# A change to a kernel

A Trainium2 kernel in Tile. Each change is traced through the code before it is run; then its result is given, and at the end why.

## The inputs

From the reference program:

~~~python
D_MODEL = 1024
BATCH = 1
SEQ = 2048
DEPTH = 1
HEAD_DIM = 64
ATTN_WIDTH = D_MODEL // 2
CONV_WIDTH = D_MODEL // 4
POOL_WIDTH = D_MODEL // 4
MIX_WIDTH = ATTN_WIDTH + CONV_WIDTH + POOL_WIDTH
N_Q_HEADS = ATTN_WIDTH // HEAD_DIM
N_KV_HEADS = 2
KV_WIDTH = N_KV_HEADS * HEAD_DIM
CONV_K = 3
POOL_WINDOWS = (2, 4, 8, 16)
POOL_GROUP = POOL_WIDTH // len(POOL_WINDOWS)
IN_WIDTH = ATTN_WIDTH + 2 * KV_WIDTH + 3 * CONV_WIDTH + POOL_WIDTH
D_FF = 4 * D_MODEL
WINDOW = 128
BLOCK = 128
N_BUCKETS = 32
MAX_DISTANCE = 128
EPS = 1e-6
NEG = -1e30
kernel_name = "hymba_style_conv_swa_pool_hybrid"
_drawn_inputs = setup_inputs
def setup_inputs(seed: int = 0) -> dict:
    key = jax.random.key(seed)
    ks = jax.random.split(key, 14)
    f32 = jnp.float32
    nrm = lambda k, shape, s: jax.random.normal(k, shape, f32) * s
    return {
        "x": nrm(ks[0], (BATCH, SEQ, D_MODEL), 1.0),
        "norm1": 1.0 + nrm(ks[1], (DEPTH, D_MODEL), 0.02),
        "w_in": nrm(ks[2], (DEPTH, D_MODEL, IN_WIDTH), D_MODEL ** -0.5),
        "conv_w": nrm(ks[3], (DEPTH, CONV_K, CONV_WIDTH), CONV_K ** -0.5),
        "sinks": nrm(ks[4], (DEPTH, N_Q_HEADS), 0.5),
        "pool_w": nrm(ks[5], (DEPTH, len(POOL_WINDOWS), POOL_GROUP, POOL_GROUP), POOL_GROUP ** -0.5),
        "pool_scale": 1.0 + nrm(ks[6], (DEPTH, POOL_WIDTH), 0.02),
        "w_out": nrm(ks[7], (DEPTH, MIX_WIDTH, D_MODEL), MIX_WIDTH ** -0.5),
        "norm2": 1.0 + nrm(ks[8], (DEPTH, D_MODEL), 0.02),
        "w1": nrm(ks[9], (DEPTH, D_MODEL, D_FF), D_MODEL ** -0.5),
        "w2": nrm(ks[10], (DEPTH, D_FF, D_MODEL), D_FF ** -0.5),
        "rel_bias": nrm(ks[11], (N_BUCKETS, N_Q_HEADS), 0.2),
        "final_norm": 1.0 + nrm(ks[12], (D_MODEL,), 0.02),
    }
def setup_inputs(seed=0):
    import zlib
    import numpy as np
    out = dict(_drawn_inputs(seed))
    spreads = {}
    factors = {'norm1': 3.039,
     'sinks': 64.0,
     'pool_scale': 30.387,
     'norm2': 13.27,
     'rel_bias': 3.468,
     'final_norm': 8.313}
    for name, (base, spread) in spreads.items():
        noise = np.random.default_rng([zlib.crc32(name.encode()), seed]).standard_normal(out[name].shape)
        drawn = base * np.exp(spread * noise) if base else spread * noise
        out[name] = __import__('jax').numpy.asarray(drawn.astype(out[name].dtype))
    for name, factor in factors.items():
        out[name] = (out[name] * factor).astype(out[name].dtype)
    return out
~~~

## The kernel

This version passes the check below. Parts that the changes do not touch are left out, as marked.

~~~python
import math
from contextlib import ExitStack
import numpy as np
import concourse.bass as bass
import concourse.tile as tile
from concourse import mybir
from concourse._compat import with_exitstack
from concourse.masks import make_identity
F32 = mybir.dt.float32
F32R = mybir.dt.float32r
I32 = mybir.dt.int32
AF = mybir.ActivationFunctionType
ALU = mybir.AluOpType
AX = mybir.AxisListType
PSUM = bass.MemoryType.PSUM
DRAM = bass.MemoryType.DRAM
P = 128
D = 1024
KC = D // P
S = 2048
T = 512
NB = S // T
HD = 64
NH = 8
NKV = 2
DFF = 4096
NBUCKET = 32
MAXDIST = 128
WINDOW = 128
EPS = 1e-6
NEG = -1e30
POOL_WINDOWS = (2, 4, 8, 16)
ELEN = 384
OPS = ("B11", "T2", "B21", "T3", "T1", "T4", "B22")
OPS2 = ("B11", "T1", "T2", "T3", "B22", "B21", "T4")
WITH = {"B11": "A11", "B21": "A12", "T2": "S2", "T3": "S3", "T1": "S1", "B22": "S4", "T4": "A22"}
PG1, PG2, PGF = 0, 8, 16
PCW = 24
PPS = 30
PIW = 32
PIC = 34
PSK = PIC + 32
NPAR = PSK + NH
IN_ORDER = (4, 0, 1, 5, 2, 3, 12, 13, 8, 10, 6, 9, 11, 7)
HC = KC // 2
TM, TH = 2 * T, T
NP = S // TM
NQ = DFF // P // 2
RING, LEAD = 6, 5
ON_DVE = ((2, 5), (5,))
SUM_POOL = ("S1", "S2")
FIRST = ((0, 1, 2), (0, 3, 4), (3, 5, 6), (5, 7, 8))
NEARLY = 5
NTAKE = 4
LAST_DVE = range(28, 44, 2)
NKEEP = NQ - RING
def f32(ap):
    return ap.bitcast(F32)
@with_exitstack
def tile_trunk(
    ctx: ExitStack,
    tc: tile.TileContext,
    xT: bass.AP,
    win: bass.AP,
    wout: bass.AP,
    w1: bass.AP,
    w2: bass.AP,
    par: bass.AP,
    rel: bass.AP,
    oneh: bass.AP,
    pw: bass.AP,
    outT: bass.AP,
):
    nc = tc.nc
    pe, act, dve, gp, sp = nc.tensor, nc.scalar, nc.vector, nc.gpsimd, nc.sync
    cst = ctx.enter_context(tc.tile_pool(name="cst", bufs=1, side="left"))
    wp = ctx.enter_context(tc.tile_pool(name="wp", bufs=2, side="left"))
    dr = ctx.enter_context(tc.tile_pool(name="dr", bufs=1, space=DRAM))
    def opened(name, **kw):
        st = ExitStack()
        return st.enter_context(tc.tile_pool(name=name, reuse_waits="tile", **kw)), st
    raw_src, plan, late = [], [], []
    def plan_load(src):
        raw_src.append(src)
        return len(raw_src) - 1
    def halves(t):
        return t[:, : HC * P], t[:, HC * P :]
    for b in range(NB):
        for t in [win[c] for c in IN_ORDER] + [wout[c] for c in range(KC)]:
            plan += [(plan_load(h), None) for h in halves(t)]
    N1 = len(plan)
    ssum, on_dve = {}, {N1 - N1 // NB + i for i in LAST_DVE}
    def groups(p):
        return [[0, 1]] + [[q] for q in range(2, NQ)] if p else [[q] for q in range(NQ)]
    def plan_group(p, qs):
        if p:
            for i, o in enumerate(OPS):
                for q in qs:
                    n = WITH[o]
                    a = {"A11": w1[2 * q][:, : HC * P], "A12": w1[2 * q][:, HC * P :],
                         "A21": w1[2 * q + 1][:, : HC * P], "A22": w1[2 * q + 1][:, HC * P :]}
                    if i in ON_DVE[p]:
                        on_dve.add(len(plan))
                    plan.append((plan_load(a[n] if n in a else ssum[q, n]), None))
            return
        q = qs[0]
        a = dict(zip(("A11", "A12", "A21", "A22"), halves(w1[2 * q]) + halves(w1[2 * q + 1])))
        on_dve.update(len(plan) + i for i in ON_DVE[p])
        at = {n: plan_load(a[n]) for n in ("A11", "A21", "A22", "A12")}
        at["last"] = WITH[OPS[-1]]
        for o in OPS:
            if WITH[o][0] == "S":
                ssum[q, WITH[o]] = dr.tile([P, HC * P], F32, name=f"ss_{q}_{o}")
            plan.append((at, (q, WITH[o])))
    def plan_second(q, n):
        a = {"A11": w2[q, 0, 0], "A12": w2[q, 0, 1], "A21": w2[q, 1, 0], "A22": w2[q, 1, 1]}
        if n in a:
            plan.append((plan_load(a[n]), None))
            return
        x, y, op = {
# ... lines 121 to 123 left out
        if n in ("S1", "S2"):
            ssum[q, "2" + n] = dr.tile([P, HC * P], F32, name=f"st_{q}_{n}")
        r = [plan_load(a[m] if m in a else ssum[q, "2" + m]) for m in (x, y)]
        plan.append((r, (op, ssum.get((q, "2" + n)))))
    for p in range(NP):
        for qs in groups(p):
            plan_group(p, qs)
    N2 = len(plan)
    for o in OPS2:
        for q in range(NQ):
            plan_second(q, WITH[o])
    last_use = {}
    for j, (r, what) in enumerate(plan):
        if what is None:
            last_use[r] = j
        elif j >= N2:
            last_use.update({m: j for m in r})
        else:
# ... lines 142 to 146 left out
    NRAW = 6
    pT = pZ = None
    def w_load():
        i = len(raws)
        if i == len(raw_src):
            return False
        if len(ring) < NRAW or last_use[ring[-NRAW]] < len(parts):
            t = wp.tile([P, HC * P], F32, tag="raw", name=f"wr{i}", bufs=NRAW)
            sp.dma_start(t, raw_src[i])
            raws.append(t)
            ring.append(i)
            return True
        return False
    def raw(i):
        while len(raws) <= i:
            assert w_load()
        return raws[i]
    def w_sum(name, a, b, op, out=None):
        t = wp.tile([P, HC * P], F32, tag="ws", name=f"{name}_{len(parts)}", bufs=4) if out is None else out
        (gp if name in SUM_POOL else dve).tensor_tensor(out=t, in0=a, in1=b, op=op)
        sums[name] = t
    def w_src(j, r, what):
        if what is None:
            return raw(r)
        if j >= N2:
            op, keep = what
            a, b = [raw(m) for m in r]
            t = wp.tile([P, HC * P], F32, tag="ws", name=f"s2_{j}", bufs=4)
            gp.tensor_tensor(out=t, in0=a, in1=b, op=op)
            if keep is not None:
                late.append(lambda: sp.dma_start(keep, t))
            return t
        key, n = what
        if n[0] == "A":
            return raw(r[n])
        if not sums:
            a11, a21, a22 = [raw(r[f"A{i}"]) for i in (11, 21, 22)]
            w_sum("S1", a21, a22, ALU.add)
            w_sum("S2", sums["S1"], a11, ALU.subtract)
            w_sum("S3", a11, a21, ALU.subtract, a21)
        if n == "S4":
# ... lines 188 to 191 left out
    def w_split(eng=None):
        j = len(parts)
        r, what = plan[j]
        src = w_src(j, r, what).rearrange("p (k c) -> p k c", k=HC)
        if j < N2 and what and what[1] == r["last"]:
            sums.clear()
        k = NQ - (len(plan) - j)
        if 0 <= k < NKEEP:
            hi, lo = [pZ.tile([P, HC, P], F32R, tag=f"z{a}{k}", name=f"w{a}{j}") for a in "hl"]
        else:
            hi, lo = [wp.tile([P, HC, P], F32R, tag=f"w{a}", name=f"w{a}{j}", bufs=RING) for a in "hl"]
        if eng is None:
            eng = dve if j in on_dve else gp
        act.copy(hi, src)
        eng.tensor_tensor(out=lo, in0=src, in1=f32(hi), op=ALU.subtract)
        parts.append((hi, lo))
        while w_load():
            pass
    used = [0]
    def w_next(ahead=LEAD):
        i = used[0]
        used[0] += 1
        while len(parts) <= min(i + ahead, len(plan) - 1):
            w_split()
        flush()
        return parts[i]
    def flush():
        while late:
            late.pop(0)()
    def mm3(ps, hi, lo, xh, xl, first, last):
        pe.matmul(ps, hi, xh, start=first, stop=False)
        pe.matmul(ps, hi, xl, start=False, stop=False)
        return pe.matmul(ps, lo, xh, start=False, stop=last)
    prm = cst.tile([P, NPAR], F32, name="prm")
    ident = cst.tile([P, P], F32, name="ident")
    ones = cst.tile([P, 1], F32, name="ones")
    rstd2 = cst.tile([P, S // P], F32, name="rstd2")
    x1s = [dr.tile([P, S], F32, name=f"x1s_{k}") for k in range(KC)]
    x2s = {
        (p, o): dr.tile([P, HC, TH], F32, name=f"x2s_{p}_{o}") for p in range(NP) for o in OPS
    }
    hop = {(o, q): dr.tile([P, NP, TH], F32, name=f"hop_{o}_{q}") for o in OPS for q in range(NQ)}
    esc = dr.tile([NH, P, ELEN], F32, name="esc")
    rows = {a: dr.tile([1, S], F32, name=f"row_{a}") for a in ("n1", "n2")}
    pA, sA = opened("pA", bufs=1, side="right")
    pB, sB = opened("pB", bufs=1, side="left")
    ps_mm, s1 = opened("ps_mm", bufs=3, space=PSUM)
    ps_sc, s2 = opened("ps_sc", bufs=1, space=PSUM)
    ps_tr, s3 = opened("ps_tr", bufs=2, space=PSUM)
    ps_av, s4 = opened("ps_av", bufs=1, space=PSUM)
    def tmp(name):
        return pB.tile([P, T], F32, tag="tmp", name=name, bufs=4)
    def starts(w):
        return [min(o, w - P) for o in range(0, w, P)]
    def rstd_of(acc, r, offs, psp, tag, name):
        n = r.shape[-1]
        ps = psp.tile([P, T], F32, tag=tag, name=f"pst_{name}")
        for j, o in enumerate(offs):
            pe.matmul(ps[:, j : j + 1], acc[:, o : o + P], ones, start=True, stop=True)
        v, y, t = [cst.tile([P, 6], F32, tag=f"n{a}", name=f"n{a}_{name}", bufs=2)[:, :n] for a in "vyt"]
        dve.tensor_scalar(out=t, in0=ps[:, :n], scalar1=EPS, scalar2=None, op0=ALU.add)
        dve.tensor_scalar(out=v, in0=ps[:, :n], scalar1=EPS, scalar2=-0.5, op0=ALU.add, op1=ALU.mult)
        dve.tensor_scalar(
            out=y.bitcast(I32), in0=t.bitcast(I32), scalar1=-0.5, scalar2=1597463007.0,
            op0=ALU.mult, op1=ALU.add,
        )
        for it in range(3):
            dve.tensor_tensor(out=t, in0=y, in1=y, op=ALU.mult)
            dve.tensor_tensor(out=t, in0=t, in1=v, op=ALU.mult)
            dve.scalar_tensor_tensor(
                out=(r if it == 2 else y), in0=t, scalar=1.5, in1=y, op0=ALU.add, op1=ALU.mult
            )
    def row_store(r, a, t0, w, psp, tag, name, t):
        n = r.shape[-1]
        ps = psp.tile([P, T], F32, tag=tag, name=f"pr_{name}")
        pe.transpose(ps[:n, :P], r, ident)
        t = t[:n, :P]
        act.copy(t, ps[:n, :P])
        m, rest = w // P, w % P
        row = rows[a][:, t0 : t0 + w]
        def store():
            sp.dma_start(row[:, : m * P].rearrange("o (n u) -> (o n) u", n=m), t[:m])
            if rest:
                sp.dma_start(row[:, m * P :], t[m : m + 1, P - rest :])
        late.append(store)
    def row_load(out, a, t0):
        w = out.shape[-1]
        sp.dma_start(out, rows[a][:, t0 : t0 + w].to_broadcast([P, w]))
    def bcast(r, w, psp, tag, name):
        ps = psp.tile([P, T], F32, tag=tag, name=f"pbc_{name}")[:, :w]
        for j, o in enumerate(starts(w)):
            a = j * P - o
            pe.matmul(ps[:, j * P : o + P], r[:, j : j + 1].to_broadcast([P, P]), ident[:, a:], start=True, stop=True)
        return ps
    xr, xhl, rbs, nacc = {}, {}, {}, {}
    def norm_load(b, k):
        t = pA.tile([P, T], F32, tag="xr", name=f"xr{b}_{k}", bufs=KC)
        sp.dma_start(t, xT[k * P : (k + 1) * P, b * T : (b + 1) * T])
        xr[b, k] = t
    def norm_square(b, k, eng):
        if k == 0:
            nacc[b] = pB.tile([P, T], F32, tag="acc", name=f"acc{b}")
            act.activation(nacc[b], xr[b, k], AF.Square)
            return
        sq = tmp(f"sq{b}_{k}")
        act.activation(sq, xr[b, k], AF.Square)
        eng.tensor_tensor(out=nacc[b], in0=nacc[b], in1=sq, op=ALU.add)
    nr = {}
    def norm_rstd(b):
        nr[b] = cst.tile([P, 4], F32, tag="nr", name=f"r1_{b}", bufs=2)
        rstd_of(nacc[b], nr[b], starts(T), ps_tr, "tr", f"n1_{b}")
    def norm_bcast(b):
        rbs[b] = pB.tile([P, T], F32, tag="rb", name=f"rb{b}")
        if b == 0:
            act.copy(rbs[b], bcast(nr[b], T, ps_tr, "tr", f"n1_{b}"))
        else:
            row_load(rbs[b], "n1", b * T)
    def norm_apply(b, k):
        if k == 0:
            xhl[b] = (
                pA.tile([P, KC, T], F32R, tag="xh", name=f"xh{b}"), pA.tile([P, KC, T], F32R, tag="xl", name=f"xl{b}")
# ... lines 313 to 325 left out
    bias = pA.tile([P, NH, 2 * P], F32, name="bias")
    oh = pA.tile([P, ELEN], F32, tag="pth", name="oh", bufs=3)
    rl = pA.tile([P, NH], F32, name="rl")
    def load_bias():
        gp.memset(oh, 0.0)
        gp.memset(rl, 1.0)
        act.dma_start(oh[0 : NBUCKET + 1], oneh)
        act.dma_start(rl[0:NBUCKET], rel)
    def build_bias():
        for h in range(NH):
            ps = ps_tr.tile([P, T], F32, tag="tr", name=f"pse{h}")
            pe.matmul(ps[:, :ELEN], rl[:, h : h + 1].to_broadcast([P, P]), oh, start=True, stop=True)
            e = tmp(f"e{h}")[:, :ELEN]
            act.copy(e, ps[:, :ELEN])
            sp.dma_start(esc[h], e)
    def skew_bias():
        full = esc[:]
        skew = bass.AP(full.tensor, full.offset + P - 1, [[ELEN - 1, P], [P * ELEN, NH], [1, 2 * P]])
        sp.dma_start(bias, skew)
    dve.memset(ones, 1.0 / D)
    warm = cst.tile([P, 1], F32, name="warm")
    act.dma_start(prm, par)
    act.activation(warm, ones, AF.Exp)
    for k in range(KC):
        norm_load(0, k)
        if k in (0, 2, 4):
# ... lines 352 to 355 left out
    make_identity(nc, ident)
    for k in range(KC + 2):
        if k < KC:
            norm_apply(0, k)
        if k < 6:
            w_split(dve)
        if k >= 2:
            norm_square(0, k - 2, gp)
    pwh = pA.tile([P, 2, P], F32R, name="pwh")
    pwl = pA.tile([P, 2, P], F32R, name="pwl")
    pwr = pA.tile([P, 2, P], F32, tag="ptl", name="pwr", bufs=3)
    gp.memset(pwr, 0.0)
    def load_pw():
        for g in range(4):
            o = (g % 2) * 64
            sp.dma_start(pwr[o : o + 64, g // 2, o : o + 64], pw[g])
    def build_pw():
        act.copy(pwh, pwr)
        dve.tensor_tensor(out=pwl, in0=pwr, in1=f32(pwh), op=ALU.subtract)
    Kd = pA.tile([P, 4, P + T], F32R, name="Kd")
    VV = pA.tile([P, 5, NKV, P], F32R, name="VV")
    uu = pB.tile([P, 2, 2 + T], F32, name="uu")
    pp = pB.tile([P, 2, 16 + T], F32, name="pp")
    mxh = pB.tile([P, KC, T], F32R, name="mxh")
    mxl = pB.tile([P, KC, T], F32R, name="mxl")
    gp.memset(uu[:, :, 0:2], 0.0)
    gp.memset(pp[:, :, 0:16], 0.0)
    first = {}
    latest = [None]
    def start_first(tiles):
        ws = [(w_next(0), w_next(0)) for _ in tiles]
        xh, xl = xhl[0]
        pss = [ps_mm.tile([P, T], F32, tag="mm", name=f"pj0_{i}") for i in tiles]
        for step in range(KC + 2 * len(tiles) - 2):
            for n, (w, ps) in enumerate(zip(ws, pss)):
                k = step - 2 * n
                if 0 <= k < KC:
                    hi, lo = w[k // HC]
                    mm3(ps, hi[:, k % HC], lo[:, k % HC], xh[:, k], xl[:, k], k == 0, k == KC - 1)
        first.update(zip(tiles, pss))
    def proj(b, i, mid=None, bank=None):
        if b == 0 and i in first:
            ps = first[i]
            flush()
        else:
            xh, xl = xhl[b]
            ps = ps_mm.tile([P, T], F32, tag="mm", name=f"pj{b}_{i}") if bank is None else bank
            for k in range(KC):
                if k % HC == 0:
                    hi, lo = w_next()
                if k == HC and mid:
                    mid()
                latest[0] = mm3(ps, hi[:, k % HC], lo[:, k % HC], xh[:, k], xl[:, k], k == 0, k == KC - 1)
        return ps
    def scaled(b, i, ps):
        if b:
            return ps
        z = pB.tile([P, T], F32, tag="xo", name=f"z{i}", bufs=2)
        dve.tensor_tensor(out=z, in0=ps, in1=rbs[0], op=ALU.mult)
        return z
# ... lines 416 to 431 left out
    def do_v(b, ps):
# ... lines 433 to 437 left out
        pt = ps_tr.tile([P, T], F32, tag="tr", name=f"pvt{b}")
# ... lines 439 to 445 left out
    Q = {}
    def do_q(b, i, ps):
        q = pA.tile([P, 2, T], F32R, tag=f"q{i}", name=f"q{b}_{i}")
        ql = tmp(f"ql{b}_{i}")
        for a in range(2):
            o = a * 64
            act.copy(q[o : o + 64, a], ps[o : o + 64])
            dve.tensor_tensor(
                out=ql[o : o + 64].bitcast(F32R), in0=ps[o : o + 64], in1=f32(q[o : o + 64, a]), op=ALU.subtract
            )
            z = 64 - o
            late.append(lambda o=o, z=z, a=a: sp.dma_start(f32(q[z : z + 64, a]), ql[o : o + 64]))
        Q[b, i] = q
    def att_scores(b, j, g):
        k0 = P if (b == 0 and j == 0) else 0
        n = 2 * P - k0
        sc = ps_sc.tile([P, 4, 2 * P], F32, tag="sc", name=f"sc{b}_{j}_{g}")
# ... lines 463 to 468 left out
        s = pA.tile([P, 4, 2 * P + 1], F32, tag="s", name=f"s{b}_{j}_{g}", bufs=2)
# ... lines 470 to 474 left out
        nm = cst.tile([P, 4], F32, tag="nm", name=f"nm{b}_{j}_{g}", bufs=2)
        den = cst.tile([P, 4], F32, tag="den", name=f"den{b}_{j}_{g}", bufs=2)
        rd = cst.tile([P, 4], F32, tag="rd", name=f"rd{b}_{j}_{g}", bufs=2)
# ... lines 478 to 487 left out
    def att_trans(b, j, g, s):
        pts = []
        for kh in range(1 if (b == 0 and j == 0) else 0, 2):
            ps = ps_tr.tile([P, T], F32, tag="tr", name=f"pt{b}_{j}_{g}_{kh}")
            for m in range(4):
                pe.transpose(ps[:, m * P : (m + 1) * P], s[:, m, kh * P : (kh + 1) * P], ident)
            ph = pA.tile([P, T], F32R, tag="pth", name=f"pth{b}_{j}_{g}_{kh}", bufs=3)
            pl = pA.tile([P, T], F32R, tag="ptl", name=f"ptl{b}_{j}_{g}_{kh}", bufs=3)
            act.copy(ph, ps)
            dve.tensor_tensor(out=pl, in0=ps, in1=f32(ph), op=ALU.subtract)
            pts.append((kh, ph, pl))
        return b, j, g, pts
    def att_av(b, j, g, pts):
        av = ps_av.tile([P, T], F32, tag="av", name=f"av{b}_{j}_{g}")
        for n, (kh, ph, pl) in enumerate(pts):
            pe.matmul(av, VV[:, j + kh, g], ph, start=(n == 0), stop=False)
            pe.matmul(av, VV[:, j + kh, g], pl, start=False, stop=(n == len(pts) - 1))
        return b, j, g, av
    def att_out(b, j, g, av, eng):
        rows, other = slice(g * HD, (g + 1) * HD), slice((1 - g) * HD, (2 - g) * HD)
        o = tmp(f"ao{b}_{j}_{g}")[rows]
        act.copy(o, av[other])
        dve.tensor_tensor(out=o, in0=av[rows], in1=o, op=ALU.add)
        o = o.rearrange("p (m q) -> p m q", m=4)
        hi = mxh[rows, 4:8, j * P : (j + 1) * P]
        lo = mxl[rows, 4:8, j * P : (j + 1) * P]
        act.copy(hi, o)
        eng.tensor_tensor(out=lo, in0=o, in1=f32(hi), op=ALU.subtract)
    ct = {}
    def do_C(b, i, ps):
        ct[i] = tmp(f"ct{b}_{i}")
        act.copy(ct[i], ps)
    def do_hc(b, i, ps):
        if b:
            gp.tensor_copy(uu[:, i, 0:2], uu[:, i, T : T + 2])
        (dve if b else gp).tensor_tensor(out=uu[:, i, 2:], in0=ps, in1=ct[i], op=ALU.mult)
        y = pB.tile([P, T], F32, tag="cy", name=f"cy{b}_{i}", bufs=1)
        w = [prm[:, PCW + 3 * i + n : PCW + 3 * i + n + 1] for n in range(3)]
        act.activation(y, uu[:, i, 2 : 2 + T], AF.Copy, scale=w[2])
        for n in (1, 0):
            dve.scalar_tensor_tensor(
                out=y, in0=uu[:, i, n : n + T], scalar=w[n], in1=y, op0=ALU.mult, op1=ALU.add
            )
        ct["y", i] = y
    def do_B(b, i, ps):
        o = tmp(f"bo{b}_{i}")
        dve.tensor_tensor(out=o, in0=ps, in1=ct["y", i], op=ALU.mult)
        act.copy(mxh[:, 2 + i], o)
        gp.tensor_tensor(out=mxl[:, 2 + i], in0=o, in1=f32(mxh[:, 2 + i]), op=ALU.subtract)
    def do_p(b, i, ps):
# ... lines 538 to 540 left out
        x = pp[:, i]
        def add(o, src, rows, lo, sh, dst0=0):
            gp.tensor_tensor(
                out=o[rows, lo:], in0=src[rows, lo:], in1=src[rows, lo - sh : 16 + T - sh], op=ALU.add
            )
        a = pB.tile([P, 16 + T], F32, tag="ps0", name=f"ps0{b}_{i}", bufs=1)
        c = pB.tile([P, 16 + T], F32, tag="ps1", name=f"ps1{b}_{i}", bufs=1)
# ... lines 548 to 552 left out
        else:
# ... lines 554 to 556 left out
            add(c, a, dn, 16, 8)
        ct["s", i] = ((up, c), (dn, c)) if i == 0 else ((up, a), (dn, c))
    def do_pool(b, i):
        o = tmp(f"po{b}_{i}")
        x = pp[:, i]
        for rows, c in ct["s", i]:
            dve.scalar_tensor_tensor(
                out=o[rows], in0=c[rows, 16:], scalar=prm[rows, PIW + i : PIW + i + 1], in1=x[rows, 16:],
                op0=ALU.mult, op1=ALU.subtract,
            )
            if b == 0:
                ic = prm[rows, PIC + 16 * i : PIC + 16 * i + 16]
                dve.tensor_tensor(out=o[rows, 0:16], in0=c[rows, 16:32], in1=ic, op=ALU.mult)
                dve.tensor_tensor(out=o[rows, 0:16], in0=o[rows, 0:16], in1=x[rows, 16:32], op=ALU.subtract)
        oh = tmp(f"poh{b}_{i}").bitcast(F32R)
        ol = tmp(f"pol{b}_{i}").bitcast(F32R)
        act.copy(oh, o)
        gp.tensor_tensor(out=ol, in0=o, in1=f32(oh), op=ALU.subtract)
        ct["p", i] = (oh, ol)
    def do_pmix(b, i):
        oh, ol = ct["p", i]
        ps = ps_tr.tile([P, T], F32, tag="tr", name=f"ppm{b}_{i}")
        mm3(ps, pwh[:, i], pwl[:, i], oh, ol, True, True)
        sc = prm[:, PPS + i : PPS + i + 1]
        act.activation(mxh[:, i], ps, AF.Copy, scale=sc)
        dve.scalar_tensor_tensor(
            out=mxl[:, i], in0=ps, scalar=sc, in1=f32(mxh[:, i]), op0=ALU.mult, op1=ALU.subtract
        )
    acc2 = {}
    def out_proj(b, c):
        xo = pB.tile([P, T], F32, tag="xo", name=f"xo{b}_{c}", bufs=2)
        ps = ps_mm.tile([P, T], F32, tag="mm", name=f"po{b}_{c}")
        for k in range(KC):
            if k % HC == 0:
                hi, lo = w_next()
            if k == 0:
                sp.dma_start(xo, xT[c * P : (c + 1) * P, b * T : (b + 1) * T])
            mm3(ps, hi[:, k % HC], lo[:, k % HC], mxh[:, k], mxl[:, k], k == 0, k == KC - 1)
        dve.tensor_tensor(out=xo, in0=ps, in1=xo, op=ALU.add)
        late.append(lambda: sp.dma_start(x1s[c][:, b * T : (b + 1) * T], xo))
        if c == 0:
            acc2[b] = cst.tile([P, T], F32, tag="acc2", name=f"acc2_{b}")
            act.activation(acc2[b], xo, AF.Square)
        else:
            sq = tmp(f"sr{b}_{c}")
            act.activation(sq, xo, AF.Square)
            gp.tensor_tensor(out=acc2[b], in0=acc2[b], in1=sq, op=ALU.add)
    rb2, hbs = {}, {}
    pX = None
    def norm2_rstd(b, psp, tag):
        rstd_of(acc2[b], rstd2[:, 4 * b : 4 * b + 4], starts(T), psp, tag, f"n2_{b}")
    def norm2_row(b, psp, tag, t):
        row_store(rstd2[:, 4 * b : 4 * b + 4], "n2", b * T, T, psp, tag, f"n2_{b}", t)
    def norm2_bcast(p):
        rb2[p] = pT.tile([P, TM], F32, tag="rb", name=f"rb2_{p}")
        row_load(rb2[p], "n2", p * TM)
    def norm2_scale(p, m, t):
        dve.scalar_tensor_tensor(
            out=t, in0=t, scalar=prm[:, PG2 + m : PG2 + m + 1], in1=rb2[p], op0=ALU.mult, op1=ALU.mult
        )
    def norm2_read(p, m, t):
        sp.dma_start(t, x1s[m][:, p * TM : (p + 1) * TM])
    def norm2_ops(p, o):
        pool = pH if OPS.index(o) < NEARLY else pI
        hbs[p, o] = [pool.tile([P, HC, TH], F32R, tag=f"h{a}{o}", name=f"h{a}{o}_{p}") for a in "hl"]
    def sub(out, a, b):
        return dve.tensor_tensor(out=out, in0=a, in1=b, op=ALU.subtract)
    def norm2_put(p, k, blk):
        b11, b12, b21, b22 = blk
        def put(o, x):
            late.append(lambda: sp.dma_start(x2s[p, o][:, k], x))
        def plain():
            put("B11", b11)
            put("B21", b21)
            put("B22", b22)
        def sums():
            sub(b11, b12, b11)
            put("T1", b11)
            sub(b12, b22, b12)
            put("T3", b12)
            sub(b22, b22, b11)
            put("T2", b22)
            sub(b21, b21, b22)
            put("T4", b21)
        return plain, sums
    def first_rows():
        rb2[0] = [pB.tile([P, T], F32, tag=t, name=f"rb2_0_{t}") for t in ("rb", "acc")]
        for n in range(2):
            row_load(rb2[0][n], "n2", n * TH)
    first_blk = {}
    def first_blocks(k, step):
        if step == 0:
            first_blk[k] = [pA.tile([P, T], F32, tag="xr", name=f"xb{k}_{n}", bufs=KC) for n in range(4)]
# ... lines 650 to 664 left out
    def first_load(i):
        o, k = OPS[i // HC], i % HC
        if k == 0:
            norm2_ops(0, o)
        taken[i] = pX.tile([P, TH], F32, tag="tt", name=f"xt{i}", bufs=8)
        sp.dma_start(taken[i], x2s[0, o][:, k])
    def first_take(i):
        o, k = OPS[i // HC], i % HC
        hi, lo = hbs[0, o]
        act.copy(hi[:, k], taken[i])
        sub(lo[:, k], taken[i], f32(hi[:, k]))
    units = [(j, g) for g in range(NKV) for j in range(4)]
    evac = {4: do_k, 5: do_v}
    for i in range(4):
        evac[i] = lambda b, ps, i=i: do_q(b, i, ps)
    for i in range(2):
        evac[6 + i] = lambda b, ps, i=i: do_B(b, i, ps)
        evac[8 + i] = lambda b, ps, i=i: do_C(b, i, ps)
        evac[10 + i] = lambda b, ps, i=i: do_hc(b, i, ps)
        evac[12 + i] = lambda b, ps, i=i: do_p(b, i, ps)
    NPRE = 3
    for b in range(NB):
        if b == 0:
            start_first(IN_ORDER[:3])
            load_pw()
            norm_rstd(0)
            build_bias()
            bank = ps_sc.tile([P, 2, T], F32, tag="sc", name="pj0_q")
            first[IN_ORDER[3]] = proj(0, IN_ORDER[3], bank=bank[:, 0])
            norm_bcast(0)
            build_pw()
            skew_bias()
        for i in IN_ORDER[:NPRE]:
            ps = proj(b, i)
            evac[i](b, scaled(b, i, ps))
        if b:
            norm2_rstd(b - 1, ps_tr, "tr")
        st1, st2 = {}, {}
        for n, i in enumerate(IN_ORDER[NPRE:]):
            if n < KC and b + 1 < NB:
                norm_load(b + 1, n)
            def mid(n=n):
                if 2 <= n < 10:
                    st2[n] = att_trans(*st1.pop(n - 2))
            ps = proj(b, i, mid)
            if b and n == 1:
                norm2_row(b - 1, ps_tr, "tr", tmp(f"row2_{b}"))
            if 2 <= n < 10:
                av = att_av(*st2.pop(n))
            evac[i](b, scaled(b, i, ps))
            if 2 <= n < 10:
                att_out(*av, dve if n > 5 else gp)
            if n < 8:
                st1[n] = att_scores(b, *units[n])
            if n == 5:
                do_pool(b, 0)
            elif n == 7:
                do_pool(b, 1)
                do_pmix(b, 0)
            elif n == 9:
                do_pmix(b, 1)
            if 2 <= n < 4 and b + 1 < NB:
                norm_square(b + 1, n - 2, gp)
            if b + 1 == NB:
                with tc.issue_after(latest[0].ins):
                    if n == 0:
                        first_rows()
                    for k, at in enumerate(FIRST):
                        for step in range(3):
                            if n == at[step]:
                                first_blocks(k, step)
        if b + 1 == NB:
            sA.close()
            pH, sH = opened("pH", bufs=1, side="right")
            pX, sX = opened("pX", bufs=1, side="right")
        for c in range(KC):
            if b + 1 < NB:
                if c < 2:
                    for k in range(2 + c * 6 // 2, 2 + (c + 1) * 6 // 2):
                        norm_square(b + 1, k, dve)
                elif c == 2:
                    norm_rstd(b + 1)
                elif c == 3:
                    row_store(nr[b + 1], "n1", (b + 1) * T, T, ps_tr, "tr", f"n1_{b + 1}", tmp(f"row1_{b}"))
                elif c == 4:
                    norm_bcast(b + 1)
                else:
                    for k in {5: (0, 1), 6: (2, 3, 4), 7: (5, 6, 7)}[c]:
                        norm_apply(b + 1, k)
            else:
                per = NEARLY * HC / KC
                if c == 0:
                    for i in range(int(per)):
# ... lines 758 to 769 left out
    psb, t1 = opened("psb", bufs=7, space=PSUM)
    psh, t2 = opened("psh", bufs=1, space=PSUM)
    def um(name):
        return pT.tile([P, TH], F32, tag="u", name=name, bufs=18)
    def vm(name):
        return pT.tile([P, TM], F32, tag="v", name=name, bufs=2)
    def bank(name):
        return psb.tile([P, T], F32, tag="b", name=name)
    def add(out, a, b, eng=dve):
        return eng.tensor_tensor(out=out, in0=b, in1=a, op=ALU.add)
    def norm2_blocks(p, k, step, t={}):
# ... lines 781 to 792 left out
    def norm2_take(p, o):
        norm2_ops(p, o)
        hi, lo = hbs[p, o]
        for k in range(HC):
            t = um(f"xu{p}_{o}_{k}")
            sp.dma_start(t, x2s[p, o][:, k])
            act.copy(hi[:, k], t)
            (gp if k == 3 else dve).tensor_tensor(out=lo[:, k], in0=t, in1=f32(hi[:, k]), op=ALU.subtract)
    def mlp1(p, q):
        def prod(o):
            hi, lo = w_next()
            xh, xl = hbs[p, o]
            b = bank(f"b{o}_{p}_{q}")
            for k in range(HC):
                mm3(b, hi[:, k], lo[:, k], xh[:, k], xl[:, k], k == 0, k == HC - 1)
            return b
        def put(o, t):
            late.append(lambda: sp.dma_start(hop[o, q][:, p], t))
        def square(out, t, src):
            act.activation(t, src, AF.Relu)
            act.activation(out, t, AF.Square)
# ... lines 814 to 830 left out
        b = prod("T1")
        h22 = um(f"h22_{p}_{q}")
        add(h22, h21, b)
        add(u, u, b)
# ... lines 835 to 843 left out
        add(u, u, b)
        s1, s2, s3, s4 = [um(f"{n}_{p}_{q}") for n in ("s1", "s2", "s3", "s4")]
        h12 = psh.tile([P, TH], F32, tag="h", name=f"h12_{p}_{q}")
        square(h12, u, u)
# ... lines 848 to 855 left out
        yield
    ev = {}
    def on(key, f, *a):
        ev.setdefault(key, []).append(lambda: f(*a))
    for o in OPS[NEARLY:]:
        norm2_take(0, o)
    on((0, 0, 2), norm2_rstd, NB - 1, psb, "b")
    on((0, 1, 4), lambda: norm2_row(NB - 1, psb, "b", um("row2")))
    on((0, 3, 0), norm2_bcast, 1)
    for k in range(HC):
        on((0, 4 + 2 * k, 0), norm2_blocks, 1, k, 0)
        on((0, 4 + 2 * k, 4), norm2_blocks, 1, k, 1)
        on((0, 5 + 2 * k, 1), norm2_blocks, 1, k, 2)
    for i, o in enumerate(OPS):
        on((0, NQ - 1, min(2 * i, 6)) if i < NTAKE else (1, 0, i - NTAKE), norm2_take, 1, o)
    def run(key):
        for f in ev.get(key, ()):
            f()
    for p in range(NP):
        for qs in groups(p):
            tiles = [mlp1(p, q) for q in qs]
            for i in range(len(OPS)):
                for q, t in zip(qs, tiles):
                    next(t)
                    run((p, q, i))
    flush()
    for st in (sT, sI, sH):
        st.close()
    pG, sG = opened("pG", bufs=1, side="right")
    pY, sY = opened("pY", bufs=1, side="right")
    pZ, sZ = opened("pZ", bufs=1, side="left")
    y = {(p, c): pY.tile([P, HC, TH], F32, tag=f"y{c}{p}", name=f"y{c}_{p}") for p in range(NP) for c in (11, 12, 21, 22)}
    def place(p, c):
        return c // 10 - 1, p * TM + (c % 10 - 1) * TH
    def x_load(t, p, c, j):
        m, a = place(p, c)
        sp.dma_start(t[:, j], x1s[2 * j + m][:, a : a + TH])
    stage = {}
    def x_stage(p, c):
        stage[p, c] = pG.tile([P, HC, TH], F32, tag="xs", name=f"xs{c}_{p}", bufs=1)
        for j in range(HC):
            x_load(stage[p, c], p, c, j)
    def y_add(p, c, b):
        add(y[p, c], y[p, c], y[p, b] if b in (11, 12, 21, 22) else stage[p, c])
# ... lines 900 to 905 left out
    def b_load():
        o, q, ps, cs = steps[len(braw)]
        n, w = ps.stop - ps.start, cs.stop - cs.start
        t = pG.tile([P, NP, TH], F32, tag="br", name=f"br{len(braw)}", bufs=4)[:, :n, :w]
        mark["sp"] = sp.dma_start(t, hop[o, q][:, ps, cs])
        braw.append(t)
    def b_split():
        i = len(bparts)
        src = braw[i]
        _, n, w = src.shape
        hi, lo = [
            pG.tile([P, NP, TH], F32R, tag=f"b{a}", name=f"b{a}{i}", bufs=3)[:, :n, :w] for a in "hl"
        ]
        mark["act"] = act.copy(hi, src)
        mark["dve"] = sub(lo, src, f32(hi))
        bparts.append((hi, lo))
    def b_next(i):
        while len(braw) <= min(i + 3, len(steps) - 1):
            b_load()
        while len(bparts) <= min(i + 2, len(steps) - 1):
            b_split()
        return bparts[i]
    acc3, r3, rb3 = {}, {}, {}
    def y_of(p, f, n, cs):
        return y[p, (11, 12, 21, 22)[2 * (f % 2) + n]][:, f // 2, cs]
    def final_square(p, n, f, cs, first):
        if first:
            acc3[p, n] = pG.tile([P, TH], F32, tag="acc", name=f"acc3_{p}_{n}", bufs=3)
            act.activation(acc3[p, n][:, cs], y_of(p, f, n, cs), AF.Square)
            return
        w = cs.stop - cs.start
        sq = pG.tile([P, TH], F32, tag="sq", name=f"sq_{p}_{n}_{f}_{cs.start}", bufs=2)[:, :w]
        act.activation(sq, y_of(p, f, n, cs), AF.Square)
        add(acc3[p, n][:, cs], acc3[p, n][:, cs], sq, gp)
    def final_rstd(p, n, cs):
        w = cs.stop - cs.start
        offs = starts(w)
        r = cst.tile([P, 6], F32, tag="nr3", name=f"r3_{p}_{n}_{cs.start}", bufs=2)[:, : len(offs)]
        rstd_of(acc3[p, n][:, cs], r, offs, psb, "b", f"n3_{p}_{n}_{cs.start}")
        r3[p, n, cs.start] = r
    def final_bcast(p, n, cs):
        w = cs.stop - cs.start
        rb3[p, n, cs.start] = bcast(r3[p, n, cs.start], w, psb, "b", f"n3_{p}_{n}_{cs.start}")
    def final_mul(p, n, f, cs):
        t = y_of(p, f, n, cs)
        dve.scalar_tensor_tensor(
            out=t, in0=t, scalar=prm[:, PGF + f : PGF + f + 1], in1=rb3[p, n, cs.start], op0=ALU.mult, op1=ALU.mult
        )
        a = p * TM + n * TH
        late.append(lambda: sp.dma_start(outT[f * P : (f + 1) * P, a + cs.start : a + cs.stop], t))
    ev = {}
    full = slice(0, TH)
    S0, S1, S2, S3, S4, S5, SA, SB, SC, SE = [i * NQ for i in range(10)]
    for p in range(NP):
        for j in range(HC):
            on(S0 + 4 + 2 * j + p, x_load, y[p, 11], p, 11, j)
            on(S0 + 5 + 2 * j + p, x_load, y[p, 22], p, 22, j)
        on(S1 + 1 + p, y_add, p, 11, 21)
        on(S2 + 1 + p, y_add, p, 22, 12)
        on(S3 + 1 + p, y_add, p, 12, 21)
        on(S3 + 3 + 5 * p, x_stage, p, 12)
        on(S3 + 6 + 5 * p, y_add, p, 12, 0)
        on(S4 + 1 + p, y_add, p, 22, 21)
        on(S4 + 3 + 5 * p, x_stage, p, 21)
        on(S4 + 6 + 5 * p, y_add, p, 21, 0)
        for f in range(KC):
            on(S5 + 1 + p + f // 4 * 3 + f % 4 * 3, final_square, p, 1, f, full, f == 0)
            g = SA + 1 + p * 7
            on(g + 3 + f // 2, final_mul, p, 1, f, full)
        on(g, final_rstd, p, 1, full)
        on(g + 2, final_bcast, p, 1, full)
        for j in range(HC):
            on(SA + 8 + p * 4 + j, final_square, p, 0, 2 * j, full, j == 0)
    for a, s, p, w in ((0, SB, 0, TH), (0, SC, 1, TH // 2)):
        cs = slice(a, a + w)
        for j in range(HC):
            on(s, final_square, p, 0, 2 * j + 1, cs, False)
        on(s + 2, final_rstd, p, 0, cs)
        on(s + 4, final_bcast, p, 0, cs)
        for f in range(KC):
            on(s + 5 + f, final_mul, p, 0, f, cs)
    def evac(o, p, j, cs, ps):
        t = {"B11": 21, "T1": 12, "T2": 21, "T3": 21, "B22": 12, "B21": 11, "T4": 21}[o]
        t = y[p, t][:, j, cs]
        if o in ("B11", "T1"):
            (act.copy if j % 2 else dve.tensor_copy)(t, ps)
        else:
            add(t, t, ps)
    kept, ps = {}, {}
    for i, (o, q, pp_, cs) in enumerate(steps):
# ... lines 996 to 1005 left out
        for j in range(HC):
            for n, p in enumerate(passes):
                if q == 0:
                    if len(ps) % 8 == 7 and len(passes) == NP:
                        ps[p, j] = psh.tile([P, T], F32, tag="h", name=f"o{i}_{p}_{j}")[:, :w]
                    else:
                        ps[p, j] = bank(f"o{i}_{p}_{j}")[:, :w]
                mm3(ps[p, j], hi[:, j], lo[:, j], xh[:, n], xl[:, n], q == 0, q == NQ - 1)
        if q == NQ - 1:
            for j in range(HC):
                for p in passes:
                    evac(o, p, j, cs, ps[p, j])
            ps = {}
        with ExitStack() as order:
            for ins in mark.values():
                order.enter_context(tc.issue_after(ins.ins))
            run(i)
    cs = slice(TH // 2, TH)
    for j in range(HC):
        final_square(1, 0, 2 * j + 1, cs, False)
    final_rstd(1, 0, cs)
    final_bcast(1, 0, cs)
    for f in range(KC):
        final_mul(1, 0, f, cs)
        flush()
    for st in (t2, t1, sZ, sY, sG):
        st.close()
def _one_hot():
    oh = np.zeros((NBUCKET + 1, ELEN), np.float32)
    half = NBUCKET // 2
    for n in range(ELEN):
        dist = 2 * P - 1 - n
        if 0 <= dist < WINDOW:
            d = dist
            if dist >= half:
                d = half + int(math.log(dist / half) / math.log(MAXDIST / half) * (NBUCKET - half))
            oh[min(d, NBUCKET - 1), n] = 1.0
        else:
            oh[NBUCKET, n] = NEG
    return oh
def _params(norm1, norm2, final_norm, conv_w, pool_scale, sinks):
    par = np.zeros((P, NPAR), np.float32)
    for col, g in ((PG1, norm1[0]), (PG2, norm2[0]), (PGF, final_norm)):
        par[:, col : col + KC] = g.reshape(KC, P).T
    par[:, PCW : PCW + 6] = conv_w[0].reshape(3, 2, P).transpose(2, 1, 0).reshape(P, 6)
    par[:, PPS : PPS + 2] = pool_scale[0].reshape(2, P).T
    par[:, PSK : PSK + NH] = sinks[0]
    for i in range(2):
        for a in range(2):
            w = POOL_WINDOWS[2 * i + a]
            rows = slice(64 * a, 64 * a + 64)
            par[rows, PIW + i] = 1.0 / w
            par[rows, PIC + 16 * i : PIC + 16 * i + 16] = 1.0 / np.minimum(np.arange(16) + 1, w)
    return par
def _col_tiles(w):
    r, c = w.shape
    return w.reshape(r // P, P, c // P, P).transpose(2, 1, 0, 3).reshape(c // P, P, r)
_OUT = ("out_0_dram", (D, S), "float32")
def kernel(**inputs):
# ... lines 1065 to 1071 left out
    host = {
        "xT": a["x"][0].T,
        "win": _col_tiles(a["w_in"][0]),
        "wout": _col_tiles(wo),
        "w1": _col_tiles(a["w1"][0]),
        "w2": w2.reshape(NQ, 2, 2, P, HC * P),
        "par": _params(a["norm1"], a["norm2"], a["final_norm"], a["conv_w"], a["pool_scale"], a["sinks"]),
        "rel": a["rel_bias"],
        "oneh": _one_hot(),
        "pw": a["pool_w"][0],
    }
    nc = _bacc.Bacc("TRN2", target_bir_lowering=False, num_devices=1, dynamic_dma_scratch_size=2048)
    arrays, args = {}, []
    for name, v in host.items():
        v = np.ascontiguousarray(v)
        arrays[f"in_{name}_dram"] = v
        args.append(nc.dram_tensor(f"in_{name}_dram", v.shape, mybir.dt.from_np(v.dtype), kind="ExternalInput").ap())
    args.append(nc.dram_tensor(_OUT[0], _OUT[1], F32, kind="ExternalOutput").ap())
    with tile.TileContext(nc, schedule_with_timeline_sim=True) as tc:
        tile_trunk(tc, *args)
    r = _run(nc, [arrays], core_ids=[0])
    return np.ascontiguousarray(r.results[0][_OUT[0]].T)[None]
~~~

## The check

Each version is built for the chip and then run in the instruction-level simulator with its race detector on. The run must end, and the outputs must be finite and agree with the reference within bounds. A version can fail by a data race, a semaphore race, a deadlock, NaN or inf, wrong values, a read of memory that it has not written, or a refusal by the build. The simulator fills memory that was never written with NaN and refuses most reads of bytes that still belong to an earlier tile. Tile gives a tile its slot at its first write; tiles of one tag take their slots in the order in which the code first writes them, while other ready work may be reordered; a deadlock over slots is found when the kernel is built.

## Change 1, to the kernel above

~~~diff
--- before.py
+++ after.py
@@ -85,9 +85,13 @@
         return len(raw_src) - 1
     def halves(t):
         return t[:, : HC * P], t[:, HC * P :]
+    wx = dr.tile([P, KC, 2 * P], F32, name="wx")
     for b in range(NB):
-        for t in [win[c] for c in IN_ORDER] + [wout[c] for c in range(KC)]:
-            plan += [(plan_load(h), None) for h in halves(t)]
+        for c in IN_ORDER:
+            plan += [(plan_load(h), None) for h in halves(win[c])]
+        for c in range(KC):
+            h0, h1 = halves(wout[c])
+            plan += [(plan_load([wx[:, c], h0[:, 2 * P :]]), None), (plan_load(h1), None)]
     N1 = len(plan)
     ssum, on_dve = {}, {N1 - N1 // NB + i for i in LAST_DVE}
     def groups(p):
@@ -152,7 +156,13 @@
             return False
         if len(ring) < NRAW or last_use[ring[-NRAW]] < len(parts):
             t = wp.tile([P, HC * P], F32, tag="raw", name=f"wr{i}", bufs=NRAW)
-            sp.dma_start(t, raw_src[i])
+            if isinstance(raw_src[i], list):
+                a = 0
+                for src in raw_src[i]:
+                    sp.dma_start(t[:, a : a + src.shape[-1]], src)
+                    a += src.shape[-1]
+            else:
+                sp.dma_start(t, raw_src[i])
             raws.append(t)
             ring.append(i)
             return True
@@ -243,11 +253,13 @@
         return pB.tile([P, T], F32, tag="tmp", name=name, bufs=4)
     def starts(w):
         return [min(o, w - P) for o in range(0, w, P)]
-    def rstd_of(acc, r, offs, psp, tag, name):
+    def rstd_of(accs, r, offs, psp, tag, name):
         n = r.shape[-1]
         ps = psp.tile([P, T], F32, tag=tag, name=f"pst_{name}")
+        accs = accs if isinstance(accs, list) else [accs]
         for j, o in enumerate(offs):
-            pe.matmul(ps[:, j : j + 1], acc[:, o : o + P], ones, start=True, stop=True)
+            for i, acc in enumerate(accs):
+                pe.matmul(ps[:, j : j + 1], acc[:, o : o + P], ones, start=i == 0, stop=i == len(accs) - 1)
         v, y, t = [cst.tile([P, 6], F32, tag=f"n{a}", name=f"n{a}_{name}", bufs=2)[:, :n] for a in "vyt"]
         dve.tensor_scalar(out=t, in0=ps[:, :n], scalar1=EPS, scalar2=None, op0=ALU.add)
         dve.tensor_scalar(out=v, in0=ps[:, :n], scalar1=EPS, scalar2=-0.5, op0=ALU.add, op1=ALU.mult)
@@ -361,17 +373,32 @@
             w_split(dve)
         if k >= 2:
             norm_square(0, k - 2, gp)
-    pwh = pA.tile([P, 2, P], F32R, name="pwh")
-    pwl = pA.tile([P, 2, P], F32R, name="pwl")
     pwr = pA.tile([P, 2, P], F32, tag="ptl", name="pwr", bufs=3)
     gp.memset(pwr, 0.0)
     def load_pw():
         for g in range(4):
             o = (g % 2) * 64
             sp.dma_start(pwr[o : o + 64, g // 2, o : o + 64], pw[g])
-    def build_pw():
-        act.copy(pwh, pwr)
-        dve.tensor_tensor(out=pwl, in0=pwr, in1=f32(pwh), op=ALU.subtract)
+    rowt = {}
+    def load_rows():
+        for i in range(2):
+            for a in range(2):
+                rowt[i, a] = pA.tile([P, T], F32, tag="xr", name=f"wr{i}_{a}", bufs=KC)
+                sp.dma_start(
+                    rowt[i, a].rearrange("p (c n) -> p c n", n=P),
+                    wout.rearrange("c p r -> p c r")[:, a * HC : (a + 1) * HC, i * P : (i + 1) * P],
+                )
+    def build_rows():
+        for i in range(2):
+            act.activation(pwr[:, i], pwr[:, i], AF.Copy, scale=prm[:, PPS + i : PPS + i + 1])
+            t = pA.tile([P, 2 * T], F32, tag="s", name=f"wx{i}", bufs=2)
+            for a in range(2):
+                ps = ps_tr.tile([P, T], F32, tag="tr", name=f"pwx{i}_{a}")
+                pe.matmul(ps, pwr[:, i], rowt[i, a], start=True, stop=True)
+                act.copy(t[:, a * T : (a + 1) * T], ps)
+            late.append(
+                lambda i=i, t=t: sp.dma_start(wx[:, :, i * P : (i + 1) * P], t.rearrange("p (c n) -> p c n", n=P))
+            )
     Kd = pA.tile([P, 4, P + T], F32R, name="Kd")
     VV = pA.tile([P, 5, NKV, P], F32R, name="VV")
     uu = pB.tile([P, 2, 2 + T], F32, name="uu")
@@ -568,20 +595,8 @@
                 ic = prm[rows, PIC + 16 * i : PIC + 16 * i + 16]
                 dve.tensor_tensor(out=o[rows, 0:16], in0=c[rows, 16:32], in1=ic, op=ALU.mult)
                 dve.tensor_tensor(out=o[rows, 0:16], in0=o[rows, 0:16], in1=x[rows, 16:32], op=ALU.subtract)
-        oh = tmp(f"poh{b}_{i}").bitcast(F32R)
-        ol = tmp(f"pol{b}_{i}").bitcast(F32R)
-        act.copy(oh, o)
-        gp.tensor_tensor(out=ol, in0=o, in1=f32(oh), op=ALU.subtract)
-        ct["p", i] = (oh, ol)
-    def do_pmix(b, i):
-        oh, ol = ct["p", i]
-        ps = ps_tr.tile([P, T], F32, tag="tr", name=f"ppm{b}_{i}")
-        mm3(ps, pwh[:, i], pwl[:, i], oh, ol, True, True)
-        sc = prm[:, PPS + i : PPS + i + 1]
-        act.activation(mxh[:, i], ps, AF.Copy, scale=sc)
-        dve.scalar_tensor_tensor(
-            out=mxl[:, i], in0=ps, scalar=sc, in1=f32(mxh[:, i]), op0=ALU.mult, op1=ALU.subtract
-        )
+        act.copy(mxh[:, i], o)
+        gp.tensor_tensor(out=mxl[:, i], in0=o, in1=f32(mxh[:, i]), op=ALU.subtract)
     acc2 = {}
     def out_proj(b, c):
         xo = pB.tile([P, T], F32, tag="xo", name=f"xo{b}_{c}", bufs=2)
@@ -692,13 +707,15 @@
             bank = ps_sc.tile([P, 2, T], F32, tag="sc", name="pj0_q")
             first[IN_ORDER[3]] = proj(0, IN_ORDER[3], bank=bank[:, 0])
             norm_bcast(0)
-            build_pw()
             skew_bias()
+            load_rows()
         for i in IN_ORDER[:NPRE]:
             ps = proj(b, i)
             evac[i](b, scaled(b, i, ps))
         if b:
             norm2_rstd(b - 1, ps_tr, "tr")
+        else:
+            build_rows()
         st1, st2 = {}, {}
         for n, i in enumerate(IN_ORDER[NPRE:]):
             if n < KC and b + 1 < NB:
@@ -720,9 +737,6 @@
                 do_pool(b, 0)
             elif n == 7:
                 do_pool(b, 1)
-                do_pmix(b, 0)
-            elif n == 9:
-                do_pmix(b, 1)
             if 2 <= n < 4 and b + 1 < NB:
                 norm_square(b + 1, n - 2, gp)
             if b + 1 == NB:
@@ -859,9 +873,9 @@
         ev.setdefault(key, []).append(lambda: f(*a))
     for o in OPS[NEARLY:]:
         norm2_take(0, o)
-    on((0, 0, 2), norm2_rstd, NB - 1, psb, "b")
-    on((0, 1, 4), lambda: norm2_row(NB - 1, psb, "b", um("row2")))
-    on((0, 3, 0), norm2_bcast, 1)
+    on((0, 1, 2), norm2_rstd, NB - 1, psb, "b")
+    on((0, 2, 4), lambda: norm2_row(NB - 1, psb, "b", um("row2")))
+    on((0, 3, 2), norm2_bcast, 1)
     for k in range(HC):
         on((0, 4 + 2 * k, 0), norm2_blocks, 1, k, 0)
         on((0, 4 + 2 * k, 4), norm2_blocks, 1, k, 1)
@@ -941,18 +955,19 @@
         w = cs.stop - cs.start
         offs = starts(w)
         r = cst.tile([P, 6], F32, tag="nr3", name=f"r3_{p}_{n}_{cs.start}", bufs=2)[:, : len(offs)]
-        rstd_of(acc3[p, n][:, cs], r, offs, psb, "b", f"n3_{p}_{n}_{cs.start}")
+        a = acc3[p, n]
+        rstd_of([a[0][:, cs]] + a[1:] if isinstance(a, list) else a[:, cs], r, offs, psb, "b", f"n3_{p}_{n}_{cs.start}")
         r3[p, n, cs.start] = r
     def final_bcast(p, n, cs):
         w = cs.stop - cs.start
         rb3[p, n, cs.start] = bcast(r3[p, n, cs.start], w, psb, "b", f"n3_{p}_{n}_{cs.start}")
-    def final_mul(p, n, f, cs):
+    def final_mul(p, n, f, cs, eng=sp):
         t = y_of(p, f, n, cs)
         dve.scalar_tensor_tensor(
             out=t, in0=t, scalar=prm[:, PGF + f : PGF + f + 1], in1=rb3[p, n, cs.start], op0=ALU.mult, op1=ALU.mult
         )
         a = p * TM + n * TH
-        late.append(lambda: sp.dma_start(outT[f * P : (f + 1) * P, a + cs.start : a + cs.stop], t))
+        late.append(lambda: eng.dma_start(outT[f * P : (f + 1) * P, a + cs.start : a + cs.stop], t))
     ev = {}
     full = slice(0, TH)
     S0, S1, S2, S3, S4, S5, SA, SB, SC, SE = [i * NQ for i in range(10)]
@@ -1021,12 +1036,18 @@
                 order.enter_context(tc.issue_after(ins.ins))
             run(i)
     cs = slice(TH // 2, TH)
+    w = TH // 2
+    acc3[1, 0] = [acc3[1, 0]]
     for j in range(HC):
-        final_square(1, 0, 2 * j + 1, cs, False)
+        if j % 2 == 0:
+            sq = pG.tile([P, TH], F32, tag="sq", name=f"sql_{j}", bufs=2)
+        t = sq[:, j % 2 * w : j % 2 * w + w]
+        act.activation(t, y_of(1, 2 * j + 1, 0, cs), AF.Square)
+        acc3[1, 0].append(t)
     final_rstd(1, 0, cs)
     final_bcast(1, 0, cs)
     for f in range(KC):
-        final_mul(1, 0, f, cs)
+        final_mul(1, 0, f, cs, act if f % 2 else sp)
         flush()
     for st in (t2, t1, sZ, sY, sG):
         st.close()
@@ -1078,7 +1099,7 @@
         "par": _params(a["norm1"], a["norm2"], a["final_norm"], a["conv_w"], a["pool_scale"], a["sinks"]),
         "rel": a["rel_bias"],
         "oneh": _one_hot(),
-        "pw": a["pool_w"][0],
+        "pw": a["pool_w"][0].transpose(0, 2, 1),
     }
     nc = _bacc.Bacc("TRN2", target_bir_lowering=False, num_devices=1, dynamic_dma_scratch_size=2048)
     arrays, args = {}, []
~~~

### Trace

1. Hunks in order.
 - `wx`, a DRAM tile [128, 8, 256]; each `wout` first half becomes a two-part source list.
 - `w_load` issues one DMA per part into a "raw" slot.
 - `rstd_of` takes a list and accumulates in PSUM.
 - `pwh`/`pwl`/`build_pw` go; `load_rows` (tag "xr") and `build_rows` (tags "s", "tr") come.
 - `do_pool` writes `mxh`/`mxl` itself; `do_pmix` and its calls go.
 - `load_rows`/`build_rows` are called in block 0.
 - Three second-norm events shift.
 - `final_rstd`/`final_mul` take a list and an engine.
 - The tail keeps four squares in two "sq" tiles and sends odd outputs by `act`.
 - Host `pw` is transposed per group.

2. Algebra. The old path was (pool @ pw) * scale, then `wout` rows. The new weight must be W[in, :] = sum over out of pw[in,out] * scale[out] * wout[out, :]. The matmul computes lhsT.T @ rhs, so `pwr[:, i]` must have out on partitions and in on columns. The host passes `transpose(0, 2, 1)`, so `pw[g]` is [out, in], put on the diagonal at o = 0 or 64, with the rest zero from `gp.memset(pwr, 0.0)`. The scale `prm[:, PPS + i]` is per partition, and `par` holds `pool_scale[0].reshape(2, P).T`, so partition p is out feature i*128+p. The orientation is right.

3. Right-hand side. `_col_tiles` gives wout[c][p, k*128+n] = wo[k*128+p, c*128+n]. `rowt[i, a]` takes c = 4a..4a+3 and columns i*128..i*128+127, hence [p, 4, 128] holding row block k=i. Viewed as [128, 512], that is one full bank of fp32 in `ps`. Is k = 0, 1 the pool block? `do_pool` writes `mxh[:, i]`, conv uses `mxh[:, 2 + i]`, attention 4:8, and the removed `do_pmix` also wrote `mxh[:, i]`. The lines that order `wo` are left out, but the diff does not alter that order.

4. Result layout. `t` is [128, 1024], half a at columns a*512, so column c*128+n for c = 0..7. The store goes to `wx[:, :, i*128:(i+1)*128]`, shape [128, 8, 128], matching `t.rearrange` with n=128. `wx[:, c]` is then [128, 256] with block i at i*128, exactly what `wout[c]` columns 0..255 held. `h0[:, 2 * P :]` is 256 wide and goes to columns 256..511. All 512 columns of the raw slot are written, and both i loops cover all of `wx`.

5. Is `wx` read before it is written in code order? Each block has 14*2 + 8*2 = 44 plan entries; the first `wx` source is raw index 28. `w_load` issues it only if `last_use[22] < len(parts)`, i.e. 23 parts exist. By `build_rows`, `start_first` consumed 6 parts and `proj` of `IN_ORDER[3]` two more; its last call has i=7 and ahead=5, so 13 parts, raws to about 18. The projections of `IN_ORDER[:3]` are in `first` and only flush. `build_rows` then appends two stores, and the n=0 projection (also in `first`) calls `flush()`. The stores are thus traced well before index 28, and Tile derives the read-after-write wait, through DMA completion.

6. Slots of "xr" (8). `xr0_0..7` fill them. The four `rowt` tiles take the first four, whose readers (`norm_apply`, `norm_square`) are traced in the preamble; part of `norm_apply` is not shown. `norm_load(1, n)` starts after `build_rows`, whose matmuls are the last `rowt` readers. Can SP block itself? The `rowt` DMAs are issued on SP before the `wx` stores, and they wait only on earlier work, so PE, then ACT, then the store all progress. That order has no cycle.

7. Slots of "s" (2). The old tile is [P, 4, 257] = 1028 words; the new one is 1024, so the tag does not grow. wx0 and wx1 take both slots; the first `att_scores` tile comes after the n=0 flush and waits for a store already issued. "tr" has 2 banks and each `pwx` bank is emptied by `act.copy`, so four rotate. `pwr` holds one of three "ptl" slots until its matmuls, earlier than any `att_trans`.

8. Legality. The matmuls are F32 on both operands with N=512 into F32 PSUM, as are the bias matmuls with N=384. `act.activation` with a [128,1] scale in place on SBUF matches the ScalarE affine. In `do_pool`, `act.copy` to F32R `mxh` and a `gp` subtraction of SBUF operands touch no PSUM. `ct["p", i]` has no reader left among the printed lines.

9. Does accumulation in `rstd_of` disturb neighbouring columns? The start flag clears the written bits over the whole bank, not the data, as the Trainium skill's PSUM page states. The loop finishes all accumulators of column j before j+1, so a cleared bit belongs only to a finished column. With five accumulators: start on i=0, stop on i=4. A one-element list gives the old start and stop.

10. Tail. `acc3[1, 0]` becomes a list after the step loop, so no event calls `final_square` on a list. For j=0..3 tile `sql_0` serves j=0,1 at columns 0 and 256, and `sql_2` serves j=2,3. Both stay live until the matmuls: two slots, two tiles, earlier "sq" tiles having been consumed by `add`. `a[0][:, cs]` is [128, 256]; the others are 256 wide already, and `starts(256)` = [0, 128] is in range. Even f reached the accumulator at SA+8+..., odd f = 1, 3, 5, 7 here: eight terms, with `ones` at 1/1024.

11. `final_mul` with `act`: `eng` and `t` are call locals, so the lambda binds properly, and the destinations in `outT` are disjoint rows. ACT issues plain HWDGE copies, legal by the Trainium skill's DMA page.

12. Shifted events. `norm2_rstd` at (0,1,2) precedes `norm2_row` at (0,2,4); its late store is flushed by a `w_next` before `norm2_bcast` at (0,3,2); the first `norm2_blocks` is at (0,4,0). Phases 2 and 4 inside a tile are unchanged, so the pressure on "b" and "u" is as at the old places. Reading `rb2[1]` stays after its load.

13. Names. `wr{i}_{a}` differs from `wr{i}`. The outer `w`, `t`, `sq` are shadowed by locals in every printed function that uses them. `wx[:, c]` is sliced before its first write, but the slice is only a view; it is read when `w_load` issues its DMA.

14. Weighing. No printed line leads to a fault. The riskiest new access is the raw load from `wx[:, c]`; the flush in the n=0 projection, ten parts ahead of the first such load, closes it. Rounding moves slightly, since the product is folded in fp32 before the hi/lo split, which should stay small. The forecast is a pass.

Verdict before the run: it passes the check (chance of passing: 88 in 100).

### Result

The version passed the check. It also gave the right result on a Trainium2 chip.

## Why change 1 passed

A near version deadlocked:

~~~text
DeadlockException: Deadlock detected!
Tile xr2_0_2172 (needed by I-2173, InstDMACopy from kernel.py::301) is waiting for a slot of tag 'xr' of pool 'pA' (bufs=8); all of that tag's slots are held by xr1_0_690, xr1_1_729, xr1_2_798, xr1_3_888, xr1_4_1006, xr1_5_1106, xr1_6_1209, xr1_7_1295.
Tile wx0_988 (needed by I-991, InstTensorCopy from kernel.py::395) is waiting for a slot of tag 's' of pool 'pA' (bufs=2); all of that tag's slots are held by s0_2_0_873, s0_3_0_974.
Tile pwx1_0_997 (needed by I-998, InstMatmult from kernel.py::394) is waiting for a slot of tag 'tr' of pool 'ps_tr' (bufs=2); all of that tag's slots are held by pwx0_0_989, pwx0_1_992.
[cut]
~~~

From that version to this one:

~~~diff
--- before.py
+++ after.py
@@ -380,17 +380,20 @@
             o = (g % 2) * 64
             sp.dma_start(pwr[o : o + 64, g // 2, o : o + 64], pw[g])
+    rowt = {}
     def load_rows():
-        for i, m in enumerate((mxh, mxl)):
-            sp.dma_start(
-                f32(m[:, 2:4]).rearrange("p a (c n) -> p (a c) n", n=P),
-                wout.rearrange("c p r -> p c r")[:, :, i * P : (i + 1) * P],
-            )
+        for i in range(2):
+            for a in range(2):
+                rowt[i, a] = pA.tile([P, T], F32, tag="xr", name=f"wr{i}_{a}", bufs=KC)
+                sp.dma_start(
+                    rowt[i, a].rearrange("p (c n) -> p c n", n=P),
+                    wout.rearrange("c p r -> p c r")[:, a * HC : (a + 1) * HC, i * P : (i + 1) * P],
+                )
     def build_rows():
-        for i, m in enumerate((mxh, mxl)):
+        for i in range(2):
             act.activation(pwr[:, i], pwr[:, i], AF.Copy, scale=prm[:, PPS + i : PPS + i + 1])
             t = pA.tile([P, 2 * T], F32, tag="s", name=f"wx{i}", bufs=2)
             for a in range(2):
                 ps = ps_tr.tile([P, T], F32, tag="tr", name=f"pwx{i}_{a}")
-                pe.matmul(ps, pwr[:, i], f32(m[:, 2 + a]), start=True, stop=True)
+                pe.matmul(ps, pwr[:, i], rowt[i, a], start=True, stop=True)
                 act.copy(t[:, a * T : (a + 1) * T], ps)
             late.append(
@@ -706,4 +709,5 @@
             norm_bcast(0)
             skew_bias()
+            load_rows()
         for i in IN_ORDER[:NPRE]:
             ps = proj(b, i)
@@ -711,4 +715,6 @@
         if b:
             norm2_rstd(b - 1, ps_tr, "tr")
+        else:
+            build_rows()
         st1, st2 = {}, {}
         for n, i in enumerate(IN_ORDER[NPRE:]):
@@ -732,8 +738,4 @@
             elif n == 7:
                 do_pool(b, 1)
-            if b == 0 and n == 0:
-                load_rows()
-            if b == 0 and n == 3:
-                build_rows()
             if 2 <= n < 4 and b + 1 < NB:
                 norm_square(b + 1, n - 2, gp)
~~~

The place most likely to break is the two slots of tag "s", which `t = pA.tile([P, 2 * T], F32, tag="s", name=f"wx{i}", bufs=2)` shares with `att_scores`. What keeps it right is `else: build_rows()`, ahead of the loop that calls `att_scores`. wx0 and wx1 find both slots free, their stores leave at the `flush()` of the n=0 projection (tile 5 is in `first`), and only then does s0_0_0 claim a slot.

The near version called `build_rows()` at `if b == 0 and n == 3:`, after four score tiles. The message says wx0 (I-991, the copy) waits on s0_2_0 and s0_3_0, and pwx1_0 waits on "tr", held by pwx0_0 and pwx0_1.

The cycle closes through code order. `act.copy(t[:, a * T : (a + 1) * T], ps)` must fill wx0 to free pwx0_0. s0_2_0 is freed by `att_trans` in the n=4 `mid`, whose "tr" tiles come after pwx1_0 in the tag. That last link is inferred, since the message is cut. xr2_0's wait is likely downstream. The rule, tiles of one tag are first written in code order, is Tile's; the message shows the holders.

The trace in hindsight. The forecast was right. Step 7 decided it: both "s" slots go to wx0 and wx1, and the first score tile waits for a store already issued; it also covers the "tr" banks. Recounted: 13 parts by `build_rows`, raw tiles up to index 18, index 28 needing 23 parts, so ten in hand; 1028 against 1024 words; eight square terms over five accumulators.

Step 14 named the `wx[:, c]` load as the riskiest access, whereas the near run broke on slots of "s" and "tr"; step 7 never followed that cycle. Steps 3 (order of `wo`) and 6 (`norm_apply`) rested partly on left-out lines. The pass settles both doubts, and the rounding doubt of step 14, in the simulator; the chip run was also right.

To carry over. When one-off work borrows slots of tags that a software-pipelined loop also uses, list the tiles still live at the call. Check whether freeing them needs later tiles of another tag that the one-off work holds.
